# A change to a kernel

A Trainium2 kernel in raw Bass. Each change is traced through the code before it is run; then its result is given, and at the end why.

## The inputs

From the reference program:

~~~python
D_MODEL = 2048
BATCH = 1
SEQ = 256
DEPTH = 1
GRID_W = 64
CTX_LEN = 256
GLA_HEADS = 4
GLA_DK = 128
GLA_DV = 256
GLA_KEY_WIDTH = GLA_HEADS * GLA_DK
GLA_VAL_WIDTH = GLA_HEADS * GLA_DV
GATE_RANK = 16
GATE_TAU = 16.0
CHUNK = 64
FOURIER_GROUPS = 4
FOURIER_GROUP_DIM = 256
FOURIER_WIDTH = FOURIER_GROUPS * FOURIER_GROUP_DIM
N_BRANCHES = 2
D_FF = 4 * D_MODEL
N_MOD = 6
EPS = 1e-6
POS_TEMP = 10000.0
IN_SPLIT_WIDTHS = (GLA_KEY_WIDTH, GLA_KEY_WIDTH, GLA_VAL_WIDTH, GLA_VAL_WIDTH,
                   GATE_RANK, GATE_RANK, FOURIER_WIDTH, N_BRANCHES * D_MODEL)
IN_WIDTH = (2 * GLA_KEY_WIDTH + 2 * GLA_VAL_WIDTH + 2 * GATE_RANK
            + FOURIER_WIDTH + N_BRANCHES * D_MODEL)
HEAD_DIM = 128
D_MIX = D_MODEL
W_A = 6 * HEAD_DIM
W_B = 6 * HEAD_DIM
N_POOL_GROUPS = 4
POOL_WINDOWS = (2, 4, 8, 16)
G_C = HEAD_DIM
W_C = N_POOL_GROUPS * G_C
D_IN_TOT = 3 * W_A + 2 * W_B + W_C
K_SHORT = 3
K_CONFORMER = 31
K_FFN = 3
D_FF_2 = 5632
RMS_EPS = 1e-6
def setup_inputs(seed=0):
    out = dict(first_inputs(seed))
    for name, value in second_inputs(seed + 1).items():
        if name != "x":
            out[name + "_2"] = value
    return out
def setup_inputs(seed=0):
    import zlib
    import numpy as np
    out = dict(_drawn_inputs(seed))
    spreads = {}
    factors = {'ctx': 3.048,
     'c_ctx': 4.659,
     'norm1_g': 2.803,
     'b_lr_f': 7.175,
     'b_lr_b': 8.0,
     'gla_norm_g': 7.379,
     'conv_b_bias_2': 5.937,
     'ln_b_bias_2': 8.0,
     'conv_ffn_bias_2': 6.973,
     'norm2_g': 4.602}
    for name, (base, spread) in spreads.items():
        noise = np.random.default_rng([zlib.crc32(name.encode()), seed]).standard_normal(out[name].shape)
        drawn = base * np.exp(spread * noise) if base else spread * noise
        out[name] = __import__('jax').numpy.asarray(drawn.astype(out[name].dtype))
    for name, factor in factors.items():
        out[name] = (out[name] * factor).astype(out[name].dtype)
    return out
~~~

## The kernel

This version passes the check below. Parts that the changes do not touch are left out, as marked.

~~~python
import concourse.bass as bass
from concourse import mybir
from contextlib import ExitStack
P = 128
D = 2048
NT = 256
KT = D // P
GC = 512
NSLOT = 4
MODS = 6
HEADS, DK, DV = 4, 128, 256
KEYW, VALW, RANK = HEADS * DK, HEADS * DV, 16
CHUNK = 128
HALF = CHUNK // 2
FGROUPS, FDIM = 4, 256
# ... lines 16 to 19 left out
C_GFFT = C_U + FGROUPS * FDIM
C_GGLA = C_GFFT + D
EPS = 1e-6
LN_EPS = 1e-5
MLP_CHUNKS = 4 * D // 2048
# ... lines 25 to 30 left out
FT = FF2 // P
PROWS = [("c", KT), ("c_ctx", KT), ("b_mod", MODS * KT), ("norm1_g", KT), ("norm2_g", KT),
         ("final_norm_g", KT), ("norm_mix_pre_2", KT), ("norm_mix_post_2", KT), ("norm_ffn_pre_2", KT),
         ("norm_ffn_post_2", KT), ("gla_norm_g", DV // P), ("conv_a_w_2", 3 * TA),
         ("conv_b_w_2", KCONV * TB), ("conv_b_bias_2", TB), ("ln_b_gain_2", TB), ("ln_b_bias_2", TB),
         ("pool_scale_2", TC), ("conv_ffn_w_2", 3 * 2 * FT), ("conv_ffn_bias_2", 2 * FT)]
COL, _n = {}, 0
for _name, _rows in PROWS:
    COL[_name] = _n
    _n += _rows
# ... lines 41 to 46 stand in the diff
STREAM += "d" * (MLP_CHUNKS * 32 - 16 + 12 + 2) + "ffff" * 3 + "d" * (2 + 6 + 16 + 2) + "ffff"
STREAM += "d" * (2 + 20 * 4 + 44)
PIECE = [(k, j) for k, c in enumerate(STREAM) for j in range({"m": 0, "d": 2, "l": 1, "f": 0}[c])]
MSLOT = [k for k, c in enumerate(STREAM) if c == "m"]
assert len(MSLOT) == EARLY + LATE
FSLOT = [k for k, c in enumerate(STREAM) if c == "f"]
WIDE, NWIDE = 40, 6
RING = [k % NWIDE if k < WIDE else k % NSLOT for k in range(len(STREAM))]
LAST, PREV, FILLS, _seen = {}, [], [], [0] * NWIDE
for k, s in enumerate(RING):
# ... lines 57 to 67 left out
def build(nc, ins, out):
    f32, f32r, u32 = mybir.dt.float32, mybir.dt.float32r, mybir.dt.uint32
# ... lines 70 to 72 left out
    with ctx:
# ... lines 74 to 88 left out
        (mrow, cv, posc, macc, stage, _, posc2, sx, post) = overlay(
# ... lines 90 to 94 left out
            [("post", [P, D], f32)])
# ... lines 96 to 109 left out
        oss = sb("oss", [P, 2, 2 * HEADS])
        (hh, hl, xN, gN) = overlay(
            "region_h", 32768,
            [("hh", [P, KT, NT], f32r), ("hl", [P, KT, NT], f32r)],
            [("xN", [P, 2, D], f32), ("gN", [P, 2, D], f32)])
        (ch, cl, lab, keb, tq, state, dft, smid, mh, ml, _, dh, dl, hf) = overlay(
# ... lines 116 to 122 stand in the diff
            [("hf", [P, KT, NT], f32)])
        (xT, kiT, qdT, sT, wlr, lrT, dec, con2, yfh, yfl, xT2) = overlay(
            "region_x", 16384,
            [("xT", [P, KT, NT], f32)],
            [("kiT", [P, HEADS * P], f32), ("qdT", [P, HEADS * P], f32), ("sT", [P, 2, HEADS * P], f32),
             ("wlr", [LRW, KEYW], f32), ("lrT", [LRW, 2 * NT], f32),
             ("dec", [P, HEADS, 2], f32), ("con2", [P, 6 * P + 4], f32)],
            [("yfh", [P, 8, NT], f32r), ("yfl", [P, 8, NT], f32r)],
            [("xT2", [P, KT, NT], f32)])
        (ctxT, csig, raw2, qn, kn, vn, un, ckn, cvn, oh, ol, sg, osb, pbuf, uT, cacc, yT, up1, up2, um1, um2, xy, yy, yN) = overlay(
# ... lines 133 to 135 left out
            [("qn", [P, 2, KEYW], f32), ("kn", [P, 2, KEYW], f32), ("vn", [P, 2, VALW], f32),
             ("un", [P, 2, 1024], f32), ("ckn", [P, 2, KEYW], f32), ("cvn", [P, 2, VALW], f32)],
            [("oh", [P, 8, NT], f32r), ("ol", [P, 8, NT], f32r), ("sg", [P, 8, NT], f32),
             ("osb", [P, 2, VALW], f32), ("pbuf", [P, 2, 2 * NT], f32)],
# ... lines 140 to 142 left out
            [("yN", [P, 2, D], f32)])
        fss = sb("fss", [P, 3, 2, 4])
        gates = nc.dram_tensor("gates", [6, P, 4 * NT], f32, kind="Internal").ap()
        acc = [ctx.enter_context(nc.psum_tensor(f"acc{i}", [P, 4 * NT], f32)) for i in range(2)]
        mp = [ctx.enter_context(nc.psum_tensor(f"mp{i}", [P, 4 * NT], f32)) for i in range(2)]
        sqb = macc[:, :, :].rearrange("p g n -> p (g n)")
        g1b = pbuf[:, :, :].rearrange("p t n -> p (t n)")
# ... lines 150 to 156 left out
        tiles = lambda ap: ap.rearrange("p (t n) -> p t n", n=NT)
# ... lines 158 to 160 left out
        names = """hi_n lo_n used mod_used cz_ok c_in par_in con_in x_in ctx_in csig_ok csl_ok cv_ok xt_sb xn_ok ma_ok mo_ok mod_acc macc_n sgm_ok gate_out gate_in0 gate_in1 sg_in
# ... lines 162 to 164 left out
            st_ok sm_ok dec_ok o_ok oss_ok ort_ok ons_ok oT_ps ot_ok ohi_ok olo_ok p_ps p_sb y_ps yhi_ok ylo_ok
# ... lines 166 to 170 left out
        S = {n: sem(n) for n in names}
# ... lines 172 to 188 left out
        def load_mod(sp, st, n):
            for _ in range(n):
# ... lines 191 to 196 left out
        def hi_piece(act, st):
# ... lines 198 to 203 left out
            nc.scalar.activation(whi[:, r, :], raw_slot(k)[:, 2 * GC * j:2 * GC * (j + 1)], ACT.Copy)\
                .then_inc(S["hi_n"], 1)
            st.p += 1
        def lo_piece(dve, st):
# ... lines 208 to 212 left out
            nc.vector.tensor_tensor(wlo[:, r, :], raw_slot(k)[:, 2 * GC * j:2 * GC * (j + 1)],
                                    whi[:, r, :].bitcast(f32), ALU.subtract).then_inc(S["lo_n"], 1)
            st.p += 1
        def conv_hi(act, st, n=8, met=None):
            st.e += n if met is None else met
            for _ in range(min(n, len(PIECE) - st.p)):
                hi_piece(act, st)
        def conv_lo(dve, st, n=8, met=None, behind=None):
            st.e += n if met is None else met
            for _ in range(min(n, len(PIECE) - st.p)):
# ... lines 223 to 227 left out
        def feature_piece(pe, st, i, hi, lo, k0, nkt=KT, w=GC):
            r = st.p % 4
            pe.wait_ge(S["lo_n"], st.p + 1)
            for k in range(2 * GC // w):
                kt = k0 + k
                for t in range(w // P):
                    dst = acc[i][:, t * NT:(t + 1) * NT]
                    cols = slice(k * w + t * P, k * w + (t + 1) * P)
                    begin = kt == 0 and t % 2 == 0
                    nc.tensor.matmul(dst, whi[:, r, cols], hi[:, kt, :], start=begin, stop=False,
                                     skip_group_check=True)
                    nc.tensor.matmul(dst, whi[:, r, cols], lo[:, kt, :], start=False, stop=False,
                                     skip_group_check=True)
                    last = nc.tensor.matmul(dst, wlo[:, r, cols], hi[:, kt, :], start=False,
                                            stop=kt == nkt - 1, skip_group_check=True)
            last.then_inc(S["used"], 1)
            st.p += 1
        def token_piece(pe, st, i, k0, ctx_bank, both=(hh, hl), nkt=KT):
# ... lines 246 to 250 left out
            for k in range(2):
                kt, cols = k0 + k, slice(k * GC, (k + 1) * GC)
                for bank, off, hi, lo, t0 in outs:
                    dst = bank[:, off:off + GC]
                    nc.tensor.matmul(dst, hi[:, kt, t0:t0 + P], whi[:, r, cols], start=kt == 0, stop=False)
# ... lines 256 to 264 left out
        def mm_feature(pe, st, i, hi, lo, frees, nkt=KT, w=GC, ready=None, free=None, each=None):
# ... lines 266 to 270 left out
            for k0 in range(0, nkt, 2 * GC // w):
# ... lines 272 to 275 left out
                feature_piece(pe, st, i, hi, lo, k0, nkt, w)
        def plain_group(pe, st, i, h, frees, each, between, n):
            acc_wait(pe, st, i, frees)
            for s, k in enumerate(FSLOT[4 * n:4 * n + 4]):
                slot_in(pe, k)
                between(s)
                for j in range(4):
                    kt = 4 * s + j
                    each(kt)
                    for t in range(4):
                        last = nc.tensor.matmul(acc[i][:, t * NT:(t + 1) * NT],
                                                raw_slot(k)[:, j * GC + t * P:j * GC + (t + 1) * P], h[:, kt, :],
                                                start=kt == 0 and t % 2 == 0, stop=kt == KT - 1,
                                                skip_group_check=True)
                last.then_inc(S["f_used"], 1)
        def mm_lr(pe, st, i):
# ... lines 292 to 294 left out
            for kt in range(KT):
                cols = slice(kt * LRW, (kt + 1) * LRW)
                for x, (hi, lo) in enumerate(((hh, hl), (ch, cl))):
                    dst = acc[i][0:LRW, x * GC:x * GC + NT]
                    nc.tensor.matmul(dst, whi[:, r, cols], hi[:, kt, :], start=kt == 0, stop=False)
                    nc.tensor.matmul(dst, whi[:, r, cols], lo[:, kt, :], start=False, stop=False)
                    last = nc.tensor.matmul(dst, wlo[:, r, cols], hi[:, kt, :], start=False, stop=kt == KT - 1)
            last.then_inc(S["used"], 1)
            st.p += 1
        def mod_slot(pe, st):
# ... lines 305 to 309 left out
            rows = mp[1][:, n % 2 * GC:(n % 2 + 1) * GC]
            for t in range(4):
                last = nc.tensor.matmul(rows[32 * t:32 * t + 32, :], cv[:, 4 * s + t, :],
# ... lines 313 to 334 left out
        def mod_acc(dve, st):
# ... lines 336 to 343 left out
            for t in range(4):
                kt, part = 4 * s + t, raw_slot(k)[:, t * GC:(t + 1) * GC]
                if kt == 0:
                    ins = nc.vector.tensor_scalar(macc[:, g % 2, :], part, csl[:, 0:1], None, ALU.mult)
                else:
                    ins = nc.vector.scalar_tensor_tensor(macc[:, g % 2, :], part, csl[:, kt:kt + 1],
# ... lines 350 to 356 left out
        def late_turn(pe, st, bank):
            for i, g in enumerate(range(st.t, late_groups(st.p))):
# ... lines 359 to 365 left out
        def late_out(dve, st, bank, p):
            for i, g in enumerate(range(st.t, late_groups(p))):
# ... lines 368 to 385 left out
            for i in range(2):
                eng.wait_ge(acc_free[i], counts[i])
        SCANS = [(src, d, t) for src in range(2) for d in range(2) for t in ((0, 1), (1, 0))[d]]
        T_FIRST, T_QK, T_SC, T_STATE, T_FFT = 2, 1, 1, 2, 1
        T_Z, T_CUM = (2, 2, 2, 2, 3, 3, 3, 2), (1, 1, 1, 1, 2, 2, 2, 1)
        assert T_FIRST + sum(T_Z) + sum(T_CUM) + 4 * (T_QK + T_SC + 2 * T_STATE + 2 * T_FFT) == 8 * FILL
# ... lines 392 to 397 stand in the diff
                                        start=begin and t == 0, stop=end and t == 3)
            return last
        def norm_squares(act, k, src, ready=None):
            for q in range(4):
                n = 4 * k + q
                if n >= 2:
# ... lines 404 to 406 left out
                nc.scalar.activation(tiles(tmp[:, q % 2, :]), src[:, 4 * q:4 * q + 4, :], ACT.Square)\
# ... lines 408 to 417 left out
        def norm_root(act, k, bank, n=D, e=0):
# ... lines 419 to 421 left out
            nc.scalar.activation(root[:, :], bank[:, 0:NT], ACT.Sqrt, bias=eps[:, e:e + 1],
                                 scale=1.0 / n).then_inc(S["rt_ok"], 1)
# ... lines 424 to 428 left out
        def apply_dve(dve, n0, r, jobs):
            def times(i):
                n = n0 + i
                src, hi, lo, a, cnt = jobs[i]
                if n >= 2:
                    dve.wait_ge(S["lo_ok"], n - 1)
                nc.vector.tensor_tensor(tiles(tmp[:, n % 2, 0:cnt * NT]), src[:, a:a + cnt, :],
# ... lines 436 to 438 left out
            for i, (src, hi, lo, a, cnt) in enumerate(jobs):
                if i + 1 < len(jobs):
                    times(i + 1)
                apply_lo(dve, n0 + i, hi, lo, a, cnt)
        def apply_lo(dve, n, hi, lo, a, cnt=4):
            dve.wait_ge(S["hi_ok"], n + 1)
            nc.vector.tensor_tensor(lo[:, a:a + cnt, :], tiles(tmp[:, n % 2, 0:cnt * NT]),
                                    hi[:, a:a + cnt, :].bitcast(f32),
                                    ALU.subtract).then_inc(S["lo_ok"], 1)
        def apply_act(act, n0, jobs):
            for i, (hi, src, scale, shift, a, cnt) in enumerate(jobs):
# ... lines 450 to 454 left out
                for t in range(cnt):
                    kt = a + t
                    part = tmp[:, n % 2, t * NT:(t + 1) * NT]
                    last = nc.scalar.activation(part, part if src is None else src[:, kt, :], ACT.Identity,
                                                bias=shift(kt) if shift else 0.0, scale=scale(kt))
                last.then_inc(S["t2_ok"], 1)
                act.wait_ge(S["t2_ok"], n + 1)
                nc.scalar.activation(hi[:, a:a + cnt, :], tiles(tmp[:, n % 2, 0:cnt * NT]), ACT.Copy)\
# ... lines 463 to 468 left out
        def _(sp):
# ... lines 470 to 493 left out
            for j in range(4):
                for name, slot in (("w_in", 48 + 4 * j), ("w_in", 50 + 4 * j), ("w_fourier_out", 2 * j),
# ... lines 496 to 540 left out
        def _(pool):
# ... lines 542 to 570 left out
        def _(act):
# ... lines 572 to 586 left out
            def first(q, v):
                hi, src = ((hh, xT), (ch, ctxT))[v]
# ... lines 589 to 591 left out
                apply_act(act, 2 * q + v, [(hi, src, lambda kt: mpre[:, v, 1, kt:kt + 1],
# ... lines 593 to 603 left out
            def evict_ctx(i, dst):
                act.wait_ge(S["used"], st.e)
                src = mp[1 - i][:, :].rearrange("p (t n) -> p t n", t=2)
                nc.scalar.activation(dst, src, ACT.Copy).then_inc(acc_free[i], 1)
# ... lines 608 to 616 left out
            dst = lrT[:, :].rearrange("p (x n) -> p x n", x=2)
            nc.scalar.activation(dst[0:RANK], src[0:RANK], ACT.Copy)
            nc.scalar.activation(dst[32:32 + RANK], src[32:32 + RANK], ACT.Copy).then_inc(acc_free[0], 1)
            ticks = [0]
            def tick(count):
                for _ in range(count):
# ... lines 623 to 637 left out
            for m, (src, d, t) in enumerate(SCANS):
# ... lines 639 to 644 left out
                nc.scalar.activation(tq[:, 0, :], tq[:, 0, :], ACT.Exp, scale=-1.0).then_inc(S["a_self"], 1)
# ... lines 646 to 652 left out
                nc.scalar.activation(dec[:, :, :].rearrange("p h c -> p (h c)"), mp[0][:, 0:2 * HEADS],
                                     ACT.Exp).then_inc(S["dec_ok"], 1)
                nc.scalar.activation(tq[:, 1, :], mp[1][:, 0:GC], ACT.Exp).then_inc(S["kexp_ok"], 1)
                if src:
                    nc.scalar.activation(tmp[:, 0, 0:GC], mp[1][:, GC:2 * GC], ACT.Exp)
                    nc.scalar.activation(tmp[:, 0, GC:2 * GC], mp[1][:, GC:2 * GC], ACT.Exp, scale=-1.0)\
# ... lines 659 to 662 left out
                    for h in range(HEADS):
                        last = nc.scalar.activation(smid[:, h, :], state[:, d, h, :], ACT.Copy,
                                                    scale=dec[:, h, 1:2])
                    last.then_inc(S["sm_ok"], 1)
                tick(T_CUM[m])
                if src:
                    act.wait_ge(S["qkT_ps"], l + 1)
                    nc.scalar.activation(kiT[:, :], mp[0][:, GC:2 * GC], ACT.Copy).then_inc(S["qkT_sb"], 1)
# ... lines 671 to 675 left out
            for t in range(2):
                for h in range(HEADS):
                    n = t * HEADS + h
                    last = nc.scalar.activation(tmp[:, t, h * DV:(h + 1) * DV], osb[:, t, h * DV:(h + 1) * DV],
                                                ACT.Square, accum_out=oss[:, 0, n:n + 1])
            last.then_inc(S["oss_ok"], 1)
            act.wait_ge(S["oss_ok"], 1)
            nc.scalar.activation(oss[:, 1, :], oss[:, 0, :], ACT.Sqrt, bias=eps[:, 0:1], scale=1.0 / DV)\
                .then_inc(S["ort_ok"], 1)
            for g in range(FGROUPS):
                act.wait_ge(S["p_ps"], g + 1)
# ... lines 687 to 699 stand in the diff
                C(st, 2, met=0)
                act.wait_ge(S["ot_ok"], q + 1)
                nc.scalar.activation(oh[:, 4 * q:4 * q + 4, :], tiles(tmp[:, q, :]), ACT.Copy)\
                    .then_inc(S["ohi_ok"], 1)
            for j in range(4):
                C(st, 8 if j else 3, met=8)
# ... lines 706 to 711 left out
                nc.scalar.activation(mh[:, 4 * j:4 * j + 4, :], tiles(tmp[:, 0, :]), ACT.Copy)\
                    .then_inc(S["mhi_ok"], 1)
            for g in range(0, 4):
# ... lines 715 to 719 left out
                nc.scalar.activation(tiles(tmp[:, min(g, 1), :]), xT2[:, 4 * g:4 * g + 4, :], ACT.Square)\
                    .then_inc(S["x2_sq"], 1)
            act.wait_ge(S["x2_ps"], 1)
            nc.scalar.activation(root[:, :], mp[0][:, 0:NT], ACT.Sqrt, bias=eps[:, 0:1], scale=1.0 / D)\
                .then_inc(S["x2_rt"], 1)
            act.wait_ge(S["mod_b"], 1)
            for i, (a, n) in enumerate(N2_JOBS):
                act.wait_ge(S["tm_ok"], i + 1)
                for t in range(n):
                    kt = a + t
                    last = nc.scalar.activation(hf[:, kt, :], tmp[:, i % 2, t * NT:(t + 1) * NT], ACT.Identity,
                                                bias=mods[:, KT + kt:KT + kt + 1], scale=a2[:, kt:kt + 1])
                last.then_inc(S["t2_ok"], 1)
                act.wait_ge(S["t2_ok"], 8 + i + 1)
                nc.scalar.activation(hh[:, a:a + n, :], hf[:, a:a + n, :], ACT.Copy).then_inc(S["hi_ok"], 1)
            act.wait_ge(S["lo_ok"], LO_MIX)
            def mix_quad(g):
                act.wait_ge(acc_free[g % 2], F_MLP[g % 2] - 1 + g // 2)
                for t in range(4):
                    kt = 4 * g + t
                    last = nc.scalar.activation(hh[:, kt, :], xT2[:, kt, :], ACT.Copy, scale=gg[:, kt:kt + 1])
# ... lines 741 to 743 left out
                nc.scalar.activation(tiles(tmp[:, min(g, 1), :]), xT2[:, 4 * g:4 * g + 4, :], ACT.Square)
                for t in range(4):
                    kt = 4 * g + t
                    last = nc.scalar.activation((sqb if g else stage)[:, t * NT:(t + 1) * NT], xT2[:, kt, :],
                                                ACT.Square, scale=pcol("final_norm_g", kt))
                last.then_inc(S["x4_sq"], 1)
            for c in range(0, MLP_CHUNKS):
                for g in range(4):
# ... lines 752 to 759 left out
                    nc.scalar.activation(mh[:, 4 * g:4 * g + 4, :], tiles(tmp[:, 1, :]), ACT.Copy)\
# ... lines 761 to 767 left out
            nc.scalar.activation(root[:, :], mp[0][:, 0:NT], ACT.Sqrt, bias=eps[:, 0:1], scale=1.0 / D)\
                .then_inc(S["x4_rt"], 1)
            act.wait_ge(S["x4_s"], 1)
            nc.scalar.activation(root[:, :], sx[:, :], ACT.Sqrt, bias=eps[:, 0:1], scale=1.0 / D)\
# ... lines 772 to 778 left out
            for q in range(4):
                C(st, 2, met=2)
                for kt in range(4 * q, 4 * q + 4):
                    last = nc.scalar.activation(hf[:, kt, :], xT2[:, kt, :], ACT.Copy, scale=gg[:, kt:kt + 1])
# ... lines 783 to 793 left out
            for t in range(TC):
                last = nc.scalar.activation(uT[:, 30 + t, :], mp[0][:, t * NT:(t + 1) * NT], ACT.Copy,
                                            scale=pcol("pool_scale_2", t))
# ... lines 797 to 799 left out
            nc.scalar.activation(mh[:, TB:TB + TC, :], uT[:, 30:34, :], ACT.Copy).then_inc(S["mxh_ok"], 1)
            C(st, 2, met=2)
            act.wait_ge(S["ln_ps"], 2)
            nc.scalar.activation(root[:, :], mp[1][:, GC:GC + NT], ACT.Sqrt, bias=eps[:, 1:2], scale=1.0 / WB)\
# ... lines 804 to 807 left out
            for t in range(TB):
                last = nc.scalar.activation(uT[:, 24 + t, :], uT[:, 24 + t, :], ACT.Identity,
                                            bias=pcol("ln_b_bias_2", t), scale=pcol("ln_b_gain_2", t))
# ... lines 811 to 816 left out
            nc.scalar.activation(mh[:, 0:TB, :], uT[:, 24:30, :], ACT.Copy).then_inc(S["mxh_ok"], 1)
# ... lines 818 to 820 left out
            nc.scalar.activation(mh[:, 10:14, :], uT[:, 12:16, :], ACT.Copy).then_inc(S["mxh_ok"], 1)
            C(st, 2, met=2)
            act.wait_ge(S["a_ok"], 2)
            nc.scalar.activation(mh[:, 14:16, :], uT[:, 16:18, :], ACT.Copy).then_inc(S["mxh_ok"], 1)
            for n in range(4):
                C(st)
                i = 1 - n % 2
                if n < 3:
# ... lines 829 to 831 left out
                    nc.scalar.activation(tiles(tmp[:, n % 2, :]), yT[:, 4 * n:4 * n + 4, :], ACT.Square)\
# ... lines 833 to 845 left out
                for t in range(4):
                    last = nc.scalar.activation(um2[:, t, :], yT[:, 4 * n + t, :], ACT.Square,
                                                scale=pcol("norm_mix_post_2", 4 * n + t))
                last.then_inc(S["gy_sq"], 1)
            for i, (a, n) in enumerate(N2_JOBS):
                act.wait_ge(S["xm_ok"], i + 1)
                for kt in range(a, a + n):
                    last = nc.scalar.activation(hf[:, kt, :], xT2[:, kt, :], ACT.Copy,
                                                scale=pcol("norm_ffn_pre_2", kt))
                last.then_inc(S["hf_ok"], 1)
                act.wait_ge(S["hf_ok"], i + 1)
                nc.scalar.activation(hh[:, a:a + n, :], hf[:, a:a + n, :], ACT.Copy).then_inc(S["fh_ok"], 1)
# ... lines 858 to 860 left out
            def ffn_pair(st, c, p, n):
                for v in range(2):
# ... lines 863 to 871 left out
                    for t in range(4):
                        col = 16 * c + 4 * p + t + FT * v
                        last = nc.scalar.activation(
                            up[:, t, :], um[:, t, :], ACT.Identity,
                            bias=par[:, ds(COL["conv_ffn_bias_2"] + col, 1)],
                            scale=par[:, ds(COL["conv_ffn_w_2"] + 4 * FT + col, 1)])
# ... lines 878 to 924 left out
        def _(dve):
# ... lines 926 to 951 left out
            def scaled(v, part):
                dve.wait_ge(S["rs_ok"], v + 1)
                for q in range(4):
                    x = part[:, 4 * q:4 * q + 4, :]
                    nc.vector.tensor_tensor(x, x, rbc(v), ALU.mult).then_inc(S["xn_ok"], 1)
            def mod_gain(q):
                dve.wait_ge(S["mo_ok"], 2 * q + 2)
                for v in range(2):
                    part = mpre[:, v, 1, 4 * q:4 * q + 4]
                    last = nc.vector.scalar_tensor_tensor(part, part, 1.0, pcol("norm1_g", 4 * q, 4),
# ... lines 962 to 994 left out
            def evict(i, dst):
                group_done(dve, st)
                src = acc[i][:, :].rearrange("p (t n) -> p t n", t=2)
                nc.vector.tensor_copy(dst, src).then_inc(acc_free[i], 1)
# ... lines 999 to 1013 left out
            def tick(count):
                for _ in range(count):
# ... lines 1016 to 1019 left out
                    if j == 7 and f < 2:
                        evict(i, un[:, :, f * GC:(f + 1) * GC])
# ... lines 1022 to 1026 left out
            for m, (src, d, t) in enumerate(SCANS):
# ... lines 1028 to 1030 left out
                nc.vector.scalar_tensor_tensor(lab[:, m % 2, :], mp[0][:, GC:2 * GC], 0.0, tq[:, 0, :],
                                               ALU.min, ALU.subtract).then_inc(S["la_ok"], 1)
# ... lines 1033 to 1042 left out
                if src:
# ... lines 1044 to 1047 left out
                    nc.vector.copy_predicated(
                        sT[:, d, :].rearrange("p (h n) -> p h n", h=HEADS),
                        mask_w[d].bitcast(u32).rearrange("p (a n) -> p a n", a=1).to_broadcast([P, HEADS, P]),
                        mp[1][:, 0:GC].rearrange("p (h n) -> p h n", h=HEADS)).then_inc(S["sc_sb"], 1)
# ... lines 1052 to 1058 left out
                if not src and t == (0, 1)[d]:
                    nc.vector.tensor_copy(state[:, d, :, :].rearrange("p h n -> p (h n)"), mp[1][:, :])\
                        .then_inc(S["st_ok"], 1)
                elif not (src and t == (1, 0)[d]):
                    for h in range(HEADS):
                        last = nc.vector.scalar_tensor_tensor(
                            state[:, d, h, :], state[:, d, h, :], dec[:, h, 0:1],
                            mp[1][:, h * DV:(h + 1) * DV], ALU.mult, ALU.add)
                    last.then_inc(S["st_ok"], 1)
                tick(T_STATE)
            dve.wait_ge(S["ort_ok"], 1)
            own(nc.vector.reciprocal(oss[:, 0, :], oss[:, 1, :]))
            for t in range(2):
                for h in range(HEADS):
                    n = t * HEADS + h
                    part = osb[:, t, h * DV:(h + 1) * DV]
                    last = nc.vector.tensor_scalar(part, part, oss[:, 0, n:n + 1], None, ALU.mult)
# ... lines 1076 to 1085 stand in the diff
            dve.wait_ge(S["sg_in"], 32)
            for q in range(2):
                dve.wait_ge(S["oT_ps"], q + 1)
                for t in range(4):
                    i = 4 * q + t
                    last = nc.vector.scalar_tensor_tensor(
                        tmp[:, q, t * NT:(t + 1) * NT], mp[q][:, t * NT:(t + 1) * NT],
# ... lines 1093 to 1095 left out
            for q in range(2):
                dve.wait_ge(S["ohi_ok"], q + 1)
                nc.vector.tensor_tensor(ol[:, 4 * q:4 * q + 4, :], tiles(tmp[:, q, :]),
                                        oh[:, 4 * q:4 * q + 4, :].bitcast(f32), ALU.subtract)\
# ... lines 1100 to 1102 left out
            for j in range(4):
# ... lines 1104 to 1119 left out
                nc.vector.tensor_tensor(ml[:, 4 * j:4 * j + 4, :], tiles(tmp[:, 0, :]),
                                        mh[:, 4 * j:4 * j + 4, :].bitcast(f32), ALU.subtract)\
# ... lines 1122 to 1135 left out
            def sum_add(sem, sem_sq, q, total, part):
                dve.wait_ge(S[sem_sq], q + 1)
                nc.vector.tensor_tensor(total, total, part, ALU.add).then_inc(S[sem], 1)
# ... lines 1139 to 1155 left out
            def times(i):
# ... lines 1157 to 1159 left out
                nc.vector.tensor_tensor(tiles(tmp[:, i % 2, 0:n * NT]), xT2[:, a:a + n, :], rbc(0, n), ALU.mult)\
# ... lines 1161 to 1163 left out
            for i, (a, n) in enumerate(N2_JOBS):
# ... lines 1165 to 1167 left out
                nc.vector.tensor_tensor(hl[:, a:a + n, :], hf[:, a:a + n, :], hh[:, a:a + n, :].bitcast(f32),
                                        ALU.subtract).then_inc(S["lo_ok"], 1)
            mod_acc(dve, st)
            mod_acc(dve, st)
            def mix_lo(g):
                dve.wait_ge(S["u_hi"], g + 1)
                for t in range(4):
                    kt = 4 * g + t
                    last = nc.vector.scalar_tensor_tensor(hl[:, kt, :], xT2[:, kt, :], gg[:, kt:kt + 1],
                                                          hh[:, kt, :].bitcast(f32), ALU.mult, ALU.subtract)
# ... lines 1178 to 1182 left out
            for c in range(0, MLP_CHUNKS):
                for g in range(4):
# ... lines 1185 to 1196 left out
                    nc.vector.tensor_tensor(ml[:, 4 * g:4 * g + 4, :], tiles(tmp[:, 1, :]),
                                            mh[:, 4 * g:4 * g + 4, :].bitcast(f32), ALU.subtract)\
# ... lines 1199 to 1229 left out
            def mix_pairs(i, at):
                two = lambda ap: ap.rearrange("p (b t) n -> p b t n", b=2)
                r = rstd[:, 1:2, :].rearrange("p (a b) n -> p a b n", b=1).to_broadcast([P, 2, 2, NT])
                dst = two(uT[:, 6 * (at // 6):6 * (at // 6) + 12, :])[:, :, at % 6:at % 6 + 2, :]
                nc.vector.tensor_tensor(dst, two(tiles(acc[i][:, :])), r, ALU.mult).then_inc(acc_free[i], 1)
            def tap(i, sh):
# ... lines 1236 to 1241 left out
                else:
                    dve.wait_ge(S["tap_ok"], done + max(sh, 1))
                    w = par[:, ds(COL["conv_b_w_2"] + TB * (KCONV - 1 - sh) + i, 1)]
                    part = cacc[:, sh % 2, sh:NT]
# ... lines 1246 to 1307 left out
            src, dst = uT[:, 30:34, :], pa
            for g in range(TC):
# ... lines 1310 to 1313 left out
                part = dst[:, g, :]
# ... lines 1315 to 1317 left out
                src, dst = dst, (pb, pa)[(g + 1) % 2 == 0]
            for g in range(TC):
                w = 2 << g
                part = (pa, pb)[g % 2][:, g, :]
# ... lines 1322 to 1333 left out
            nc.vector.tensor_tensor(uT[:, 24:30, :], uT[:, 24:30, :],
                                    root[:, :].rearrange("p (a n) -> p a n", a=1).to_broadcast([P, TB, NT]),
                                    ALU.subtract).then_inc(S["ln_d"], 1)
# ... lines 1337 to 1376 left out
            def fold(total, part, first, sem):
# ... lines 1378 to 1391 left out
            for n in range(4):
# ... lines 1393 to 1403 left out
                nc.vector.tensor_copy(yT[:, 4 * n:4 * n + 4, :], tiles(acc[i][:, :])).then_inc(acc_free[i], 1)
# ... lines 1405 to 1427 left out
            for i, (a, n) in enumerate(N2_JOBS):
                dve.wait_ge(S["fh_ok"], i + 1)
                nc.vector.tensor_tensor(hl[:, a:a + n, :], hf[:, a:a + n, :], hh[:, a:a + n, :].bitcast(f32),
                                        ALU.subtract).then_inc(S["fl_ok"], 1)
# ... lines 1432 to 1534 left out
        def _(pe):
# ... lines 1536 to 1583 left out
            def tick(count):
                for _ in range(count):
# ... lines 1586 to 1594 left out
            evicted = list(st.f)
# ... lines 1596 to 1601 left out
            for m, (src, d, t) in enumerate(SCANS):
# ... lines 1603 to 1621 left out
                for h in range(HEADS):
# ... lines 1623 to 1628 left out
                if src:
                    pe.wait_ge(S["qk_ok"], l + 1)
                    for x in range(2):
                        for h in range(HEADS):
# ... lines 1633 to 1637 left out
                    for h in range(HEADS):
# ... lines 1639 to 1644 left out
                    for h in range(HEADS):
                        nc.tensor.matmul(mp[0][:, h * DV:(h + 1) * DV], sT[:, d, h * P:(h + 1) * P],
                                         v[:, t, h * DV:(h + 1) * DV], start=h % 2 == 0, stop=False,
                                         skip_group_check=True)
                if stc:
                    pe.wait_ge(S["st_ok"], stc)
                if src:
                    pe.wait_ge(S["sm_ok"], l + 1)
                    for h in range(HEADS):
                        last = nc.tensor.matmul(mp[0][:, h * DV:(h + 1) * DV], qdT[:, h * P:(h + 1) * P],
                                                smid[:, h, :], start=False, stop=True, skip_group_check=True)
                if not (src and t == (1, 0)[d]):
                    for h in range(HEADS):
                        last = nc.tensor.matmul(mp[1][:, h * DV:(h + 1) * DV],
                                                keb[:, m % 2, h * DK:(h + 1) * DK],
                                                v[:, t, h * DV:(h + 1) * DV], start=h % 2 == 0,
                                                stop=True, skip_group_check=True)
# ... lines 1662 to 1664 left out
            pe.wait_ge(S["dft_in"], 16)
            for g in range(FGROUPS):
                if g:
                    pe.wait_ge(S["p_sb"], g)
                else:
                    pe.wait_ge(S["o_ok"], 4)
# ... lines 1671 to 1697 stand in the diff
                    for f in range(4):
                        for t in range(2):
                            c0 = (4 * q + f) * P
                            last = nc.tensor.transpose(mp[q][:, f * NT + t * P:f * NT + (t + 1) * P],
                                                       osb[:, t, c0:c0 + P], ident)
                    last.then_inc(S["oT_ps"], 1)
            for j in range(4):
                for n, (hi, lo, nkt) in enumerate(((hh, hl, KT), (yfh, yfl, 8), (oh, ol, 8))):
                    if j == 0 and n == 2:
                        pe.wait_ge(S["olo_ok"], 2)
                    mm_feature(pe, st, (3 * j + n + 1) % 2, hi, lo, 1, nkt=nkt,
# ... lines 1709 to 1722 left out
            def n2_plain(kt):
                for i, (a, n) in enumerate(N2_JOBS):
# ... lines 1725 to 1787 left out
            for half in range(2):
                pe.wait_ge(S["y_sq"], 4 + half)
                for t in range(2):
                    c0 = half * GC + t * NT
                    last = nc.tensor.matmul(mp[0][:, 0:NT], ones[:, :], tmp[:, 1, c0:c0 + NT], start=False,
                                            stop=half + t == 2)
                last.then_inc(S["yq_ps"], 1)
            def hf_each(kt):
                for i, (a, n) in enumerate(N2_JOBS):
# ... lines 1797 to 1833 left out
def constants():
    import numpy as np
    t = np.arange(P)
    same = (t[:, None] // HALF) == (t[None, :] // HALF)
    s, q = t[:, None], t[None, :]
    tau = np.float32(1 / 16)
    con = np.zeros((P, NCON), np.float32)
    con[:, P + 64:P + 66] = np.arange(P)[:, None] % 32 == np.arange(2)
    con[:, 0:P] = np.eye(P)
    con2 = np.zeros((P, 6 * P + 4), np.float32)
    late = [(q >= HALF) & (s >= HALF), (q < HALF) & (s < HALF)]
    for d, (upto, beyond) in enumerate(((s <= q, s > q), (s >= q, s < q))):
        con2[:, d * P:(1 + d) * P] = (upto & late[d] & same) * tau - (beyond & late[1 - d] & same) * tau
        con2[:, (2 + d) * P:(3 + d) * P] = beyond * tau
        con2[:, (4 + d) * P:(5 + d) * P] = upto
        con2[:, 6 * P + 2 * d] = tau
        con2[:, 6 * P + 2 * d + 1] = ((t >= HALF) == bool(d)) * tau
    for g in range(4):
        w = 2 << g
# ... lines 1853 to 1859 stand in the diff
    ec = np.arange(64, dtype=np.float32)[:, None] * omega
    lay = lambda a: np.ascontiguousarray(a.T.reshape(8, P, -1).transpose(1, 0, 2)).reshape(P, -1)
    posr = lay(np.concatenate([np.sin(er), np.cos(er)], -1).astype(np.float32))
    posc = lay(np.concatenate([np.sin(ec), np.cos(ec)], -1).astype(np.float32))
    return {"con": con, "con2": con2, "dft": dft, "posr": posr, "posc": posc}
def slots(w, width=GC):
    n = 2048 // width
    k = w.shape[0] // (n * P)
    return w.reshape(k, n, P, -1, width).transpose(3, 0, 2, 1, 4).reshape(-1, P, n * width)
def kernel(**inputs):
    import numpy as np
    import concourse.bacc as bacc
    from concourse.bass_utils import run_bass_kernel_spmd as run
    x = {k: np.ascontiguousarray(v) for k, v in inputs.items()}
    arrays = dict(constants())
# ... lines 1875 to 1880 stand in the diff
        arrays[name] = slots(w[name])
    win = w["w_in"]
    arrays["w_in"] = slots(np.concatenate([win[:, C_K:C_GOUT], win[:, C_Q:C_K], win[:, C_U:C_GFFT],
                                           win[:, C_GOUT:C_LR], win[:, C_GFFT:]], 1))
    lr = np.zeros((D, LRW), np.float32)
    lr[:, 0:RANK], lr[:, 32:32 + RANK] = win[:, C_LR:C_LR + RANK], win[:, C_LR + RANK:C_U]
    arrays["w_lr_in"] = lr.reshape(KT, P, LRW).transpose(1, 0, 2).reshape(1, P, KT * LRW)
    wlr = np.zeros((LRW, KEYW), np.float32)
    for d, part in enumerate("fb"):
        wlr[32 * d:32 * d + RANK] = w["w_lr_" + part]
        wlr[32 * d + RANK] = x["b_lr_" + part][0]
# ... lines 1892 to 1894 left out
    arrays["w_in_2"] = np.concatenate([slots(np.concatenate([tile(n) for n in group], 1), P * len(group))
                                       for group in IN2_GROUPS])
    arrays["pool_w_2"] = x["pool_w_2"].reshape(TC, P, P).transpose(1, 0, 2).reshape(P, TC * P)
    arrays["post"] = np.broadcast_to(x["norm_ffn_post_2"].reshape(1, D), (P, D))
    arrays["par"] = np.concatenate([x[name].reshape(n, P) for name, n in PROWS]).T
    arrays = {k: np.ascontiguousarray(a) for k, a in arrays.items()}
# ... lines 1901 to 1903 left out
    out = nc.dram_tensor("out", (NT, D), mybir.dt.float32, kind="ExternalOutput").ap()
    build(nc, ins, out)
    r = run(nc, [{f"in_{k}": a for k, a in arrays.items()}], core_ids=[0])
    return r.results[0]["out"].reshape(1, NT, D)
~~~

## The check

Each version is built for the chip and then run in the instruction-level simulator with its race detector on. The run must end, and the outputs must be finite and agree with the reference within bounds. A version can fail by a data race, a semaphore race, a deadlock, NaN or inf, wrong values, a read of memory that it has not written, or a refusal by the build. The simulator fills memory that was never written with NaN and refuses most reads of bytes that still belong to an earlier tile. The race detector takes semaphore waits and drains, with what follows from them, as order. Queue order serves between TensorE's matmuls and transposes, except in the row-tile case below; on another engine it does not order a compute instruction's write after an earlier compute instruction's read, whatever the distance. It also counts as data races, when nothing orders them, two engines on one PSUM bank and 32-partition quadrant, reads included; two matmuls from different row tiles of one tiling mode into one bank and quadrant; and two Pool instructions in which different Q7 cores both read or both write the same 16 partitions, the cores being counted from each operand's start partition. A wait on an engine's compute instruction covers its earlier compute instructions. Most reads of SBUF or PSUM bytes last written under another tensor's name are refused, padding included.

## Change 1, to the kernel above

~~~diff
--- before.py
+++ after.py
@@ -41,6 +41,10 @@
 NPARAM = _n
 NCON = P + 4 * 16 + 2
 LRW = 64
+MIRROR = [P] + list(range(NT - 1, P, -1))
+KEEP = NT // 2 + 1
+REST = NT - KEEP
+DFT_COLS = NT + 3 * P
 EARLY, LATE = 32, 64
 STREAM = ("m" * 8 + "dd") * 4 + "dmm" * 4 + "ddd" + "mmmm" + "d" + "mmmm" + "l"
 STREAM += "ddm" * 16 + "ddm" * 16 + "ddm" * 8 + "dd" + "ffmffm" + "dd" + "ddmdmdm" * 2
@@ -116,7 +120,7 @@
             "region_a", 32768 + 512,
             [("ch", [P, KT, NT], f32r), ("cl", [P, KT, NT], f32r)],
             [("lab", [P, 2, KEYW], f32), ("keb", [P, 2, KEYW], f32), ("tq", [P, 2, KEYW], f32),
-             ("state", [P, 2, HEADS, DV], f32), ("dft", [P, 2, 2 * NT], f32),
+             ("state", [P, 2, HEADS, DV], f32), ("dft", [P, 2, DFT_COLS], f32),
              ("smid", [P, HEADS, DV], f32)],
             [("mh", [P, KT, NT], f32r), ("ml", [P, KT, NT], f32r)],
             [("behind", [P, 24], f32), ("dh", [P, KT, NT], f32r), ("dl", [P, KT, NT], f32r)],
@@ -392,6 +396,11 @@
         N2_JOBS = [(0, 2), (2, 2), (4, 4), (8, 4), (12, 4)]
         LO_MIX = 8 + len(N2_JOBS)
         OUT_JOBS = [(t, g) for t in range(2) for g in range(4)]
+        def mirrored(y, g):
+            src, dst = tiles(mp[1][:, 0:2 * NT]), y[:, 2 * g:2 * g + 2, :]
+            return [(dst[:, :, 0:KEEP], src[:, :, 0:KEEP]),
+                    (dst[:, :, KEEP:NT], src[:, ::-1, REST:0:-1]),
+                    (dst[0:1, :, KEEP:NT], src[0:1, :, REST:0:-1])]
         def ones_sum(pe, dst, part, begin, end):
             for t in range(4):
                 last = nc.tensor.matmul(dst, ones[:, :], part[:, t * NT:(t + 1) * NT],
@@ -687,13 +696,15 @@
                 if g:
                     act.wait_ge(S["y_ps"], g)
                 pv = mp[0][:, :].rearrange("p (t n) -> p t n", t=2)
-                nc.scalar.activation(pbuf[:, :, 0:NT], pv[:, :, 0:NT], ACT.Copy)
-                nc.scalar.activation(pbuf[:, :, NT:2 * NT], pv[:, :, NT:2 * NT], ACT.Copy, scale=-1.0)\
+                nc.scalar.activation(pbuf[:, :, 0:KEEP], pv[:, :, 0:KEEP], ACT.Copy)
+                nc.scalar.activation(pbuf[:, :, KEEP:NT], pv[:, :, KEEP:NT], ACT.Copy, scale=-1.0)\
                     .then_inc(S["p_sb"], 1)
                 tick(T_FFT)
                 act.wait_ge(S["y_ps"], g + 1)
-                nc.scalar.activation(yfh[:, 2 * g:2 * g + 2, :], tiles(mp[1][:, 0:2 * NT]), ACT.Copy)\
-                    .then_inc(S["yhi_ok"], 1)
+                for n, (dst, src) in enumerate(mirrored(yfh, g)):
+                    if n == 2:
+                        act.wait_ge(S["yhi_ok"], 3 * g + 2)
+                    nc.scalar.activation(dst, src, ACT.Copy).then_inc(S["yhi_ok"], 1)
                 tick(T_FFT)
             C(st, 1, met=0)
             for q in range(2):
@@ -1076,10 +1087,11 @@
             last.then_inc(S["ons_ok"], 1)
             for g in range(FGROUPS):
                 tick(T_FFT)
-                dve.wait_ge(S["yhi_ok"], g + 1)
-                nc.vector.tensor_tensor(yfl[:, 2 * g:2 * g + 2, :], tiles(mp[1][:, 0:2 * NT]),
-                                        yfh[:, 2 * g:2 * g + 2, :].bitcast(f32), ALU.subtract)\
-                    .then_inc(S["ylo_ok"], 1)
+                dve.wait_ge(S["yhi_ok"], 3 * g + 3)
+                for n, ((dst, src), (hi, _)) in enumerate(zip(mirrored(yfl, g), mirrored(yfh, g))):
+                    if n == 2:
+                        dve.wait_ge(S["ylo_ok"], 3 * g + 2)
+                    nc.vector.tensor_tensor(dst, src, hi.bitcast(f32), ALU.subtract).then_inc(S["ylo_ok"], 1)
                 tick(T_FFT)
             C(1, met=0)
             late_out(dve, st, mp[1], st.e + 2)
@@ -1671,27 +1683,28 @@
                 for dt in range(2):
                     c0 = g * FDIM + dt * P
                     for t in range(2):
-                        last = nc.tensor.matmul(mp[0][:, dt * GC:(dt + 1) * GC], un[:, t, c0:c0 + P],
-                                                dft[:, t, :], start=t == 0, stop=t == 1)
+                        last = nc.tensor.matmul(mp[0][:, dt * GC:dt * GC + NT], un[:, t, c0:c0 + P],
+                                                dft[:, t, 0:NT], start=t == 0, stop=t == 1)
                 last.then_inc(S["p_ps"], 1)
                 tick(T_FFT)
                 pe.wait_ge(S["p_sb"], g + 1)
                 if g:
-                    pe.wait_ge(S["ylo_ok"], g)
+                    pe.wait_ge(S["ylo_ok"], 3 * g)
                 for dt in range(2):
-                    for part in range(2):
+                    for part, (a, b) in enumerate(((0, KEEP), (KEEP, NT))):
                         for t in range(2):
-                            c0 = part * NT + dt * P
-                            last = nc.tensor.matmul(mp[1][:, dt * NT:(dt + 1) * NT], dft[:, t, c0:c0 + P],
-                                                    pbuf[:, t, part * NT:(part + 1) * NT],
-                                                    start=part + t == 0, stop=part + t == 2)
+                            c0 = ((0, NT + P), (NT, NT + 2 * P))[dt][part]
+                            last = nc.tensor.matmul(mp[1][:, dt * NT + part:dt * NT + part + b - a],
+                                                    dft[:, t, c0:c0 + P], pbuf[:, t, a:b],
+                                                    start=dt + part + t == 0, stop=part + t == 2,
+                                                    skip_group_check=True)
                 last.then_inc(S["y_ps"], 1)
                 tick(T_FFT)
             def o_turned(s):
                 if s != 1:
                     return
                 pe.wait_ge(S["ons_ok"], 1)
-                pe.wait_ge(S["ylo_ok"], 4)
+                pe.wait_ge(S["ylo_ok"], 12)
                 late_turn(pe, st, mp[1])
                 late_taken(pe, st)
                 for q in range(2):
@@ -1853,7 +1866,11 @@
         con[:, P + 16 * g:P + 16 * (g + 1)] = w / np.minimum(np.arange(16) + 1.0, w)
     n = np.arange(NT, dtype=np.float64)
     a = 2 * np.pi * ((n[:, None] * n[None, :]) % NT) / NT
-    dft = (np.concatenate([np.cos(a), np.sin(a)], 1) / 16).astype(np.float32)
+    half = P + 1
+    far = MIRROR
+    dft = np.concatenate([np.cos(a[:, 0:half]), np.sin(a[:, 1:half - 1]), np.cos(a[:, far]),
+                          np.sin(a[:, 0:P]), np.sin(a[:, far])], 1)
+    dft = (dft / 16).astype(np.float32)
     quarter = D // 4
     omega = np.float32(1) / (np.float32(10000.0) ** (np.arange(quarter, dtype=np.float32) / np.float32(quarter)))
     er = np.arange(NT // 64, dtype=np.float32)[:, None] * omega
@@ -1875,6 +1892,8 @@
     feature = lambda a: a.reshape(NT, KT, P).transpose(2, 1, 0).reshape(P, KT * NT)
     arrays["xT"], arrays["ctxT"] = feature(x["x"]), feature(x["ctx"])
     w = {name: a[0] for name, a in x.items() if a.ndim == 3 and name not in ("x", "ctx")}
+    rows = w["w_fourier_out"].reshape(FGROUPS, FDIM, D)
+    w["w_fourier_out"] = np.concatenate([rows[:, 0:P], rows[:, MIRROR]], 1).reshape(FGROUPS * FDIM, D)
     w["w_out_2"] = np.concatenate([w["w_out_2"][WA:], w["w_out_2"][:WA]])
     for name in ("w_mod", "w_fourier_out", "w_gla_out", "w_out", "w_mlp_in", "w_mlp_out", "w_out_2", "w_up_2",
                  "w_down_2"):
~~~

### Trace

1. Hunks in diff order.
- Globals: `MIRROR` has 1+127=128 entries (128, 255, ..., 129); `KEEP`=129, `REST`=127, `DFT_COLS`=640.
- Overlay `region_a`: `dft` grows from 512 to 640 columns per t, so `smid` moves up.
- `mirrored(y, g)`: three (dst, src) pairs over the first bank of `mp[1]` and `y[:, 2g:2g+2, :]`.
- ACT FFT loop: `pbuf` split at 129 within 256 columns; three `yfh` writes, three increments of `yhi_ok`.
- DVE FFT loop: three subtracts into `yfl`, three increments of `ylo_ok`.
- PE FFT loop: narrower first matmuls into `mp[0]`, new second matmuls into `mp[1]`, waits of `3 * g` and 12.
- `constants`: new column order of `dft`.
- `kernel`: rows of `w_fourier_out` permuted per group.

2. Space and aliasing of `region_a`. Per partition: lab 4096, keb 4096, tq 4096, state 8192, dft 2·640·4=5120, smid 4096; total 29696, below 33280 bytes. `dft` now covers 20480..25600 and `smid` 25600..29696. Both still lie in the byte range of `cl` before and of `ml` after. Does the shift create a new overlap in time? `smid` is last read by the scan matmuls; `dft` is last read by the second matmuls of g=3. The `ml` writes come later on DVE, in the j loop after `oT_ps` and `olo_ok` work. PE turns `osb` for `oT_ps` only after `ylo_ok` 12, which follows `y_ps` 4. PE's reads of both tensors therefore precede them. On the earlier side, the load of `dft` and its wait on the `cl` readers are left out; the old `dft` lay inside `cl` as well, and the load is not judged here. `smid` is filled for all four heads before PE reads it, guarded by `sm_ok`.

3. Constant columns. `cos(a[:, 0:129])` occupies 0..128, `sin(a[:, 1:128])` occupies 129..255, `cos(far)` 256..383, `sin(0:128)` 384..511, `sin(far)` 512..639. The sum 129+127+128+128+128 is 640, which equals `DFT_COLS`. The DMA line is not printed, so its form is unknown; the array and the tile agree in shape.

4. First matmuls. `dst = mp[0][:, dt * GC:dt * GC + NT]`, with `dft[:, t, 0:NT]`: bank dt, 256 columns. `start=t == 0` opens each bank separately, so neither group clears the other's bits. Result: columns 0..128 are C[d,k], k=0..128; columns 129..255 are S[d,k], k=1..127. ACT reads `pv[:, :, 0:129]` and `pv[:, :, 129:256]`, all written. `pbuf[:, :, KEEP:NT]` becomes −S by `scale=-1.0`. Are all reads of `pbuf` still covered? PE takes `pbuf[:, t, 0:129]` and `pbuf[:, t, 129:256]`: yes. Columns 256..511 of `pbuf` are now never written by these two ACT copies. The alias `g1b` spans them; its uses are in left-out lines, and no printed line reads it.

5. Second matmuls, g=0. dt=0, part 0: c0=0, cos for e=0..127, output columns 0..128. dt=0, part 1: c0=384, sin for e=0..127, output `0 + 1 : 0 + 1 + 127`, columns 1..127. dt=1, part 0: c0=256, cos(far), columns 256..384. dt=1, part 1: c0=512, sin(far), columns 257..383. The sine is zero at k=0 and k=128, so leaving those columns to part 0 is right.

6. Could the accumulation bits spoil this? `start=dt + part + t == 0` is true on one matmul only. The Trainium skill's PSUM page says that such a matmul clears the bits of the whole 2 KiB bank in the quadrants written, not just its columns. Columns 256..511 thus have clear bits, and the first dt=1 matmul overwrites 256..384; t=1 then adds. Part 1 of either dt finds its columns set and adds. The single start suits the two groups in this bank. Columns 0, 128, 256 and 384 never get a `stop=True` matmul; the page says the last flag behaves as zero, and `skip_group_check=True` is set. For g=1 the same start clears again. Odd widths 129 and 127 and the odd start column 1 are fp32, aligned to 4 bytes and inside one bank. Operands are f32, all on 128 partitions, so there are no differing row tiles.

7. Mirror arithmetic. With y[e,k] = Σ cos·C − sin·S, the symmetry is y[e, 256−k] = y[256−e, k]. Tile 0 row r is e=r. Tile 1 row r≥1 is e=256−r, row 0 is e=128. `src[:, ::-1, REST:0:-1]` swaps the tiles and walks columns 127..1, 127 elements, matching `KEEP:NT`. For dst column 129 the source is 127; for 255 it is 1. For rows r≥1 that is correct. Row 0 holds e=0 and e=128, each its own mirror; the third pair copies them without the tile swap. No column above 128 of either half is read, so the unwritten PSUM columns 129..255 and 385..511 stay untouched.

8. Legality of the new operands. The sources are PSUM views with element steps −256 and −1 in later dims and partition dim 0 unchanged. ScalarE and VectorE may read PSUM; each VectorE subtract has one PSUM input and one SBUF input. The third pair has one partition from partition 0. The Trainium skill does not say that negative steps are refused, and its VectorE page itself mentions step −1; the slicing support of the builder is not shown. This is a remaining uncertainty, not a finding.

9. ACT order. Writes n=0 and n=1 are disjoint. Write n=2 overwrites row 0 of n=1, so a same-engine WAW arises. `act.wait_ge(S["yhi_ok"], 3 * g + 2)`: g=0 waits 2, g=1 waits 5, g=3 waits 11; each is exactly the count after n=1. Only ACT raises it in the printed lines. Closed.

10. DVE order. `dve.wait_ge(S["yhi_ok"], 3 * g + 3)`: 3, 6, 12, so all three `yfh` writes are complete and ACT has left `mp[1]`. Subtract n=1 gives row 0 a wrong low part, because the high part there already comes from n=2; it is finite, and n=2 replaces it after `ylo_ok` reaches 3g+2. The final `yfl` is src−hi with matching pairs.

11. PE reuse. `pe.wait_ge(S["ylo_ok"], 3 * g)` for g=1 is 3, meaning the whole of g=0's subtracts, so the bank is free for the matmuls and ACT's reads preceded those. `mp[0]` for g+1 is still held by `p_sb` g + 1. `pbuf` for the next g is still held by `act.wait_ge(S["y_ps"], g)`. After the loop, `ylo_ok` 12 gates `late_turn` into `mp[1]` and, ahead of n=1, the use of `yfh`/`yfl`. Does an old target of 4 survive elsewhere? Every printed wait on these two semaphores has been scaled; unprinted lines cannot be checked.

12. Deadlock check: ticks keep their counts and places. Per g, PE raises p_ps, ACT p_sb, PE y_ps, ACT three yhi, DVE three ylo. Each self-wait is on an earlier instruction of the same engine. No cycle appears.

13. Weights. `rows[:, 0:P]` then `rows[:, MIRROR]`, joined on axis 1, gives features in the order of tile 0 then tile 1 within each group, which is the layout of `yfh[:, 2g + dt, :]`. The permutation precedes `slots(w[name])`. The scale 1/16 applied twice is unchanged. The output tile 1 order thus cancels in the product.

14. Weighing. No printed line shows a fault. The riskiest access is the row-0 rewrite through the reversed PSUM view, closed by the `3 * g + 2` waits on both engines; next is the shared bank with one start, closed by the bank-wide clear. Residual doubt lies in the builder's treatment of negative steps and in left-out waits and `g1b` uses. The forecast is that the version passes.

Verdict before the run: it passes the check (chance of passing: 82 in 100).

### Result

The version passed the check. It also gave the right result on a Trainium2 chip.

## Why change 1 passed

A near version failed with a data race:

~~~text
RaceCondition: Single-core race (core 0)
WRITE(yfh) without proper synchronization with prior op WRITE(yfh) which is Activation instruction #238, but this WRITE is only synchronized with Activation instructions through #235.
Prior Instruction I-1604 : ACT Activation out=[dt.float32r@yfh_set+129:[[2048, 128], [256, 2], [1, 127]]] in=[dt.float32@mp1_set+383:[[1024, 128], [-256, 2], [-1, 127]], 0, 1, 0] func=ActivationFunctionType.Copy 
Current Instruction I-1605 : ACT Activation out=[dt.float32r@yfh_set+129:[[2048, 1], [256, 2], [1, 127]]] in=[dt.float32@mp1_set+127:[[1024, 1], [256, 2], [-1, 127]], 0, 1, 0] func=ActivationFunctionType.Copy  update:S[yhi_ok]++1
~~~

From that version to this one:

~~~diff
--- before.py
+++ after.py
@@ -702,7 +702,8 @@
                 tick(T_FFT)
                 act.wait_ge(S["y_ps"], g + 1)
-                for dst, src in mirrored(yfh, g):
-                    last = nc.scalar.activation(dst, src, ACT.Copy)
-                last.then_inc(S["yhi_ok"], 1)
+                for n, (dst, src) in enumerate(mirrored(yfh, g)):
+                    if n == 2:
+                        act.wait_ge(S["yhi_ok"], 3 * g + 2)
+                    nc.scalar.activation(dst, src, ACT.Copy).then_inc(S["yhi_ok"], 1)
                 tick(T_FFT)
             C(st, 1, met=0)
@@ -1087,8 +1088,9 @@
             for g in range(FGROUPS):
                 tick(T_FFT)
-                dve.wait_ge(S["yhi_ok"], g + 1)
-                for (dst, src), (hi, _) in zip(mirrored(yfl, g), mirrored(yfh, g)):
-                    last = nc.vector.tensor_tensor(dst, src, hi.bitcast(f32), ALU.subtract)
-                last.then_inc(S["ylo_ok"], 1)
+                dve.wait_ge(S["yhi_ok"], 3 * g + 3)
+                for n, ((dst, src), (hi, _)) in enumerate(zip(mirrored(yfl, g), mirrored(yfh, g))):
+                    if n == 2:
+                        dve.wait_ge(S["ylo_ok"], 3 * g + 2)
+                    nc.vector.tensor_tensor(dst, src, hi.bitcast(f32), ALU.subtract).then_inc(S["ylo_ok"], 1)
                 tick(T_FFT)
             C(1, met=0)
@@ -1688,5 +1690,5 @@
                 pe.wait_ge(S["p_sb"], g + 1)
                 if g:
-                    pe.wait_ge(S["ylo_ok"], g)
+                    pe.wait_ge(S["ylo_ok"], 3 * g)
                 for dt in range(2):
                     for part, (a, b) in enumerate(((0, KEEP), (KEEP, NT))):
@@ -1703,5 +1705,5 @@
                     return
                 pe.wait_ge(S["ons_ok"], 1)
-                pe.wait_ge(S["ylo_ok"], 4)
+                pe.wait_ge(S["ylo_ok"], 12)
                 late_turn(pe, st, mp[1])
                 late_taken(pe, st)
~~~

The riskiest place is partition 0 of `yfh` and `yfl`. In `mirrored`, the second pair writes `dst[:, :, KEEP:NT]` on all partitions, and the third writes `dst[0:1, :, KEEP:NT]` again, because rows 0 of the two tiles mirror onto themselves. These two writes overlap on one engine.

ACT keeps them apart: each copy increments `yhi_ok`, and before `n == 2` stands `act.wait_ge(S["yhi_ok"], 3 * g + 2)`, that is 2, 5, 8, 11. The near version issued three copies with one increment and no wait. Its message names that pair: I-1604 writes `yfh_set+129` on 128 partitions and I-1605 writes the same columns on 1, synchronized only through #235 while the prior is #238.

The deciding rule comes from the message and the check: an Activation write after an overlapping Activation write needs a wait or an explicit drain.

DVE had the same overlap in `yfl`, now guarded by `dve.wait_ge(S["ylo_ok"], 3 * g + 2)`; that it would have raced alone is likely, not run. The read of `yfh` is guarded by `3 * g + 3`, since the count is now three per group.

Values hold because sources 127 down to 1 fill columns 129 to 255. The single `start` fits the bank-wide clear that the Trainium skill's PSUM page states.

The trace in hindsight. Step 9 decided it: it named the n=1 and n=2 overlap and the targets 2, 5 and 11. Step 10 did the same for `yfl`. Recounted: 29696 bytes in the scan set of `region_a`, 640 `dft` columns, sources 127 to 1.

The result settles step 8's doubt: the reversed PSUM views build and run, and the near version's message prints steps of -256 and -1 for ACT. It also settles the unprinted waits that step 11 left open, and the `dft` load of step 2.

Step 4's "never written" for `pbuf` columns 256..511 speaks of the ACT copies alone; the uses of `g1b` are left out. Step 11's "ahead of n=1" rests on the left-out call of `o_turned`.

To carry over. When a change splits one ACT or DVE write into several, check whether the pieces overlap; an overlapping later piece needs a wait that covers the earlier one, or an explicit drain, and where each piece increments the semaphore, every wait on that semaphore must follow the new count per trip.
